# A change to a kernel

A Trainium2 kernel in raw Bass for eight cores. Each change is traced through the code before it is run; then its result is given, and at the end why.

## The inputs

From the reference program:

~~~python
D_MODEL = 1024
BATCH = 8
SEQ = 4096
DEPTH = 1
HEAD_DIM = 64
N_ATTN_HEADS = 8
N_GMLP_GROUPS = 8
D_ATTN = N_ATTN_HEADS * HEAD_DIM
D_GMLP = N_GMLP_GROUPS * HEAD_DIM
D_MIX = D_ATTN + D_GMLP
D_IN = 3 * D_ATTN + 2 * D_GMLP
DILATIONS = ((128, 1), (512, 4), (2048, 16))
ROPE_THETA = 500000.0
ROPE_DIM = HEAD_DIM // 4
CHUNK = 128
D_FF = 2816
CONV_WIDTH = 3
D_PLE = 256
LN_EPS = 1e-5
ALPHA = (2.0 * DEPTH) ** 0.25
BETA = (8.0 * DEPTH) ** -0.25
NEG_INF = -1e30
def setup_inputs(seed: int = 0) -> dict:
    key = jax.random.key(seed)
    ks = jax.random.split(key, 24)
    nrm = lambda k, shape, scale: jax.random.normal(k, shape, dtype=jnp.float32) * scale
    gain = lambda k, n: 1.0 + nrm(k, (DEPTH, n), 0.01)
    bias = lambda k, n: nrm(k, (DEPTH, n), 0.01)
    x = nrm(ks[0], (BATCH, SEQ, D_MODEL), 1.0)
    p = nrm(ks[1], (DEPTH, BATCH, SEQ, D_PLE), 1.0)
    offs = jax.random.randint(ks[2], (BATCH, 1), 0, 1024, dtype=jnp.int32)
    positions = offs + jnp.arange(SEQ, dtype=jnp.int32)[None, :]
    w_in = nrm(ks[3], (DEPTH, D_MODEL, D_IN), D_MODEL ** -0.5)
    col_scale = jnp.concatenate([jnp.ones((2 * D_ATTN,), jnp.float32),
                                 jnp.full((D_ATTN,), BETA, jnp.float32),
                                 jnp.ones((2 * D_GMLP,), jnp.float32)])
    w_in = w_in * col_scale
    return {
        "x": x,
        "p": p,
        "positions": positions,
        "w_in": w_in,
        "ln_z_g": gain(ks[4], D_GMLP),
        "ln_z_b": bias(ks[5], D_GMLP),
        "w_s": nrm(ks[6], (DEPTH, N_GMLP_GROUPS, CHUNK, CHUNK), CHUNK ** -0.5),
        "b_s": 1.0 + nrm(ks[7], (DEPTH, N_GMLP_GROUPS, CHUNK), 0.01),
        "w_o": nrm(ks[8], (DEPTH, D_MIX, D_MODEL), BETA * D_MIX ** -0.5),
        "ln1_g": gain(ks[9], D_MODEL),
        "ln1_b": bias(ks[10], D_MODEL),
        "w_ff_a": nrm(ks[11], (DEPTH, D_MODEL, D_FF), BETA * D_MODEL ** -0.5),
        "w_ff_b": nrm(ks[12], (DEPTH, D_MODEL, D_FF), BETA * D_MODEL ** -0.5),
        "conv_w": nrm(ks[13], (DEPTH, CONV_WIDTH, D_FF), CONV_WIDTH ** -0.5),
        "conv_b": bias(ks[14], D_FF),
        "w_ff_down": nrm(ks[15], (DEPTH, D_FF, D_MODEL), BETA * D_FF ** -0.5),
        "ln2_g": gain(ks[16], D_MODEL),
        "ln2_b": bias(ks[17], D_MODEL),
        "w_ple_gate": nrm(ks[18], (DEPTH, D_MODEL, D_MODEL), D_MODEL ** -0.5),
        "b_ple_gate": bias(ks[19], D_MODEL),
        "w_ple_in": nrm(ks[20], (DEPTH, D_PLE, D_MODEL), BETA * D_PLE ** -0.5),
        "ln3_g": gain(ks[21], D_MODEL),
        "ln3_b": bias(ks[22], D_MODEL),
    }
~~~

## The kernel

This version passes the check below. Parts that the changes do not touch are left out, as marked.

~~~python
import numpy as np
import concourse.bass as bass
import concourse.mybir as mybir
from concourse.bass_utils import run_bass_kernel_spmd
F32 = mybir.dt.float32
BF16 = mybir.dt.bfloat16
I32 = mybir.dt.int32
AF = mybir.ActivationFunctionType
ALU = mybir.AluOpType
S = 4096
D = 1024
DFF = 2816
NF = 22
DPLE = 256
ALPHA = float(2.0 ** 0.25)
EPS = 1e-5
PI = float(np.pi)
TWO_PI = float(2 * np.pi)
C1 = 6.28125
C2 = TWO_PI - C1
KB = 1024
NT = 8
NPT = 5
NR = 10
NCHUNK = 84
NW = 8
NACC = 64
class Tick:
    def __init__(self, nc, name):
        self.sem = nc.alloc_semaphore(name)
        self.n = 0
    def up(self, ins):
        ins.then_inc(self.sem, 1)
        self.n += 1
        return self.n
def attention_tiles():
    out = []
    for n16 in range(2):
        def tok(n, r):
            return slice(2048 * n + r, 2048 * (n + 1), 16)
        for u in range(n16 + 1):
            for j in range(4):
                out.append(dict(d=16, u=u, j=j, n16=n16,
                                blk=[(tok(n16 - u, 4 * j + i), tok(n16, 4 * j + i), None, None) for i in range(4)]))
        for w in range(4 * n16, 4 * n16 + 4):
            for u in range(2):
                blk = []
                for b in range(4):
                    n = 4 * w + b
                    if n >= u:
                        blk.append((slice(128 * (n - u), 128 * (n - u + 1)), slice(128 * n, 128 * (n + 1)), n - u,
                                    slice(128 * b, 128 * (b + 1))))
                out.append(dict(d=1, u=u, w=w, n16=n16, blk=blk))
            for u in range(2 if w else 1):
                blk = []
                for r in range(4):
                    blk.append((slice(512 * (w - u) + r, 512 * (w - u + 1), 4), slice(512 * w + r, 512 * (w + 1), 4),
                                4 * (w - u) + r, slice(r, 512, 4)))
                out.append(dict(d=4, u=u, w=w, n16=n16, blk=blk))
            out[-1]["last"] = True
    return out
def build():
    nc = bass.Bass("TRN2", target_bir_lowering=False)
    def din(name, shape, dt=F32):
        return nc.dram_tensor(name, list(shape), dt, kind="ExternalInput").ap()
# ... lines 66 to 78 left out
    LNP = ("ln1_g", "ln1_b", "ln2_g", "ln2_b", "ln3_g", "ln3_b", "b_ple_gate")
# ... lines 80 to 87 left out
    out_d = nc.dram_tensor("out", [S, D], F32, kind="ExternalOutput").ap()
    tape = nc.dram_tensor("tape", [NCHUNK, 128, D], BF16).ap()
    vscr = nc.dram_tensor("vscr", [S, 512], BF16).ap()
    rope_scr = nc.dram_tensor("rope_scr", [3, 8, S], F32).ap()
    def sb(name, shape, dt, off):
        assert off % 32 == 0, (name, off)
        return nc.alloc_sbuf_tensor_at(name, list(shape), dt, offset=int(off))
    ps = nc.alloc_psum_tensor("ps", [128, 8, 512], F32)
    psb = ps.bitcast(BF16)
    CC = sb("CC", [128, 8, S], BF16, 16 * KB)
# ... lines 98 to 101 left out
    lnst = sb("lnst", [128, 4, 2, 6], F32, c0 + 1312)
    zmv = sb("zmv", [128, 4, 4], F32, c0 + 1312 + 192)
    nhalf = sb("nhalf", [128, 1], F32, c0 + 1600)
    mvr = sb("mvr", [128, 3, 4, 4], F32, c0 + 1632)
    KT = sb("KT", [128, 4, S], BF16, 82 * KB)
    XT = [sb("XT%d" % i, [128, 8, 512], BF16, 114 * KB + 8 * KB * i) for i in range(3)]
# ... lines 108 to 116 left out
    TC = sb("TC", [128, 512], F32, 191 * KB)
    TS = sb("TS", [128, 512], F32, 193 * KB)
# ... lines 119 to 129 left out
    VB = [{d: sb("VB%d_%d" % (d, i), [128, 97, 64], BF16, 114 * KB + 37248 * i + 12416 * k)
           for k, d in enumerate((1, 4, 16))} for i in range(2)]
    PT16 = sb("PT16", [128, 2, 32, 128], BF16, 187 * KB)
    PT = [sb("PT%d" % i, [128, 2, 4, 128], BF16, 203 * KB + 2 * KB * i) for i in range(NPT)]
    rc = [sb("rc%d" % i, [128, 512], F32, 213 * KB + 2 * KB * i) for i in range(2)]
    t0 = 82 * KB
    lnp = {nm: sb("lnp_" + nm, [128, D], F32, t0 + 4 * KB * i) for i, nm in enumerate(LNP)}
    gtmp = [sb("gtmp0", [128, D], F32, 110 * KB), sb("gtmp1", [128, D], F32, 219 * KB + 128)]
    x1s = [sb("x1_0", [128, 4, D], F32, 114 * KB), sb("x1_1", [128, 4, D], F32, 151 * KB)]
    wog = [sb("wog%d" % i, [128, D], BF16, 130 * KB + 2 * KB * i) for i in range(8)]
    wple = [sb("wple%d" % i, [128, D], BF16, 146 * KB + 2 * KB * i) for i in range(2)]
    gT = sb("gT", [128, NF, 512], BF16, 167 * KB)
    pT = sb("pT_sb", [128, 2, 512], BF16, 189 * KB)
    ring = [sb("ring%d" % i, [128, D], BF16, 191 * KB + 2 * KB * i) for i in range(NR)]
    abuf = [sb("abuf%d" % i, [128, 520], F32, 211 * KB + 2080 * i) for i in range(2)]
    cacc = [sb("cacc%d" % i, [128, 512], F32, 215 * KB + 128 + 2 * KB * i) for i in range(2)]
    cw = sb("cw", [128, 3 * NF], F32, 223 * KB + 256)
    cb = sb("cb", [128, NF], F32, 223 * KB + 256 + 288)
    halo = sb("halo", [128, NF, 2], F32, 223 * KB + 256 + 384)
    G = attention_tiles()
    NG = len(G)
    def sem(name):
        return nc.alloc_semaphore(name)
    s_idf, s_masks, s_invf, s_perm = (sem(n) for n in ("idf_in", "masks_in", "invf_in", "perm_in"))
    s_wsf, s_lz = sem("wsf_in"), sem("z_params_in")
    s_pos, s_rr, s_sin = (sem(n) for n in ("pos_in", "rr_made", "sin_done"))
    s_rsc, s_tab = sem("rope_out"), sem("rope_in")
# ... lines 157 to 166 left out
    s_ones = sem("vb_ones")
    s_vb = [[sem("vb_in%d_%d" % (i, j)) for j in range(4)] for i in range(2)]
    s_sc, s_exp, s_mk, s_pv = (sem(n) for n in ("scored", "exped", "masked", "pv_done"))
    s_acc, s_rc, s_norm, s_d16 = (sem(n) for n in ("acc_done", "recip_done", "attn_done", "d16_used"))
    s_lnp, s_bpl = sem("lnp_in"), sem("bpl_in")
    s_cw, s_cb, s_halo0 = (sem(n) for n in ("cw_in", "cb_in", "halo_zero"))
    s_ring = [sem("ring_in%d" % i) for i in range(NR)]
    s_wog = [sem("wog_in%d" % i) for i in range(8)]
    s_wple = [sem("wple_in%d" % i) for i in range(2)]
    s_x = [[sem("x_in%d_%d" % (i, tt)) for tt in range(4)] for i in range(2)]
    s_pT = sem("pT_in")
    s_wo, s_x1a = sem("wo_done"), sem("x1_added")
    s_mv = [sem("ln%d_meanvar" % i) for i in (1, 2, 3)]
    s_rs = [sem("ln%d_rstd" % i) for i in (1, 2, 3)]
    s_aff = [sem("ln%d_done" % i) for i in (1, 2, 3)]
    s_tr1, s_tr2, s_ct1, s_ct2 = (sem(n) for n in ("x1_transposed", "x2_transposed", "x1T_copied", "x2T_copied"))
    s_a, s_b, s_ab, s_cc, s_c2, s_gl, s_gt = (sem(n) for n in (
        "a_done", "b_done", "a_copied", "conv_tap2", "conv_taps", "gelu_done", "gated"))
    s_dn, s_wd, s_x2 = (sem(n) for n in ("down_done", "down_chunk_used", "x2_added"))
    s_gp, s_pl, s_gb, s_th, s_gm, s_x3 = (sem(n) for n in (
        "gate_done", "ple_done", "gate_biased", "gate_tanh", "gate_times", "x3_added"))
    s_out = [sem("out%d" % tt) for tt in range(4)]
    PROJ = []
    for t8 in (0, 1):
        PROJ += [("u", t8, c) for c in range(4)] + [("z", t8, c) for c in range(4)] + [("v", t8, c) for c in range(4)]
# ... lines 192 to 194 left out
    PLACE = {key: i for i, key in enumerate(PROJ)}
    def p_tile(q):
        g = G[q % NG]
        if g["d"] == 16:
            b = 16 * g["u"] + 4 * g["j"]
            return PT16[:, :, b:b + 4, :]
        return PT[PTN[q] % NPT][:, :, 0:len(g["blk"]), :]
    PTN, PVN, WIN = {}, {}, {}
    for q in range(4 * NG):
        g = G[q % NG]
        if g["d"] != 16:
            PTN[q] = len(PTN)
            if "last" in g:
                WIN[q] = len(WIN)
            else:
                PVN[q] = len(PVN)
    PTQ = {n: q for q, n in PTN.items()}
    TR2 = (0, 1, 3, 5)
    GATE = (2, 4, 7, 10)
    PLE = (3, 5, 8, 11)
    WO = (13, 14, 16, 17)
    TR1 = (16, 17, 19, 20)
    NCU = 88
    def down_bank(tt):
        return 4 + 2 * tt if tt < 2 else 2 * tt - 4
    def ln_wait(eng, ln, w, tt):
        eng.wait_ge(s_aff[ln], 4 * w + tt + 1)
    def wo_round(w):
        return 0 if w <= 1 else 2 * (w - 1)
    def gate_round(w):
        return 2 * min(w, NW - 2) + 1
    def ring_wait(pe, m):
        pe.wait_ge(s_ring[m % NR], 16 * (m // NR + 1))
    def pe_program(pe):
        def project(key):
# ... lines 230 to 259 left out
        def rope_project(t8, j):
            pe.wait_ge(s_wqk[j], 16)
            pe.wait_ge(s_xT[t8 % 3], 16 * (t8 // 3 + 1))
            if t8:
                pe.wait_ge(s_rr1, 2 * (t8 - 1) + j + 1)
            for kc in range(8):
                ins = pe.matmul(ps[:, j, :], lhsT=wqk[j][:, 128 * kc:128 * (kc + 1)], rhs=XT[t8 % 3][:, kc, :],
                                start=(kc == 0), stop=(kc == 7))
            ins.then_inc(s_rp, 1)
        def spatial(i):
            if i == 0:
                pe.wait_ge(s_wsm, 1)
            pe.wait_ge(s_zn, i + 1)
            if i >= 2:
                pe.wait_ge(s_cg, i - 1)
            for gp in range(4):
                for hf in range(2):
                    g = 2 * gp + hf
                    ins = pe.matmul(ps[64 * hf:64 * (hf + 1), 6 + i % 2, 128 * gp:128 * (gp + 1)],
                                    lhsT=zn[i % 2][:, 64 * g:64 * (g + 1)], rhs=wsm[:, g, :], start=True, stop=True)
            ins.then_inc(s_sp, 1)
# ... lines 281 to 308 left out
        def qk(q):
            g = G[q % NG]
            hp = q // NG
            if q >= 2:
                pe.wait_ge(s_exp, q - 1)
            for i, b in enumerate(g["blk"]):
                for hh in range(2):
                    po = 64 * hh
                    ins = pe.matmul(ps[:, 2 * (q % 2) + hh, 128 * i:128 * (i + 1)], lhsT=KT[po:po + 64, hp, b[0]],
                                    rhs=CC[po:po + 64, hp, b[1]], start=True, stop=True)
            ins.then_inc(s_sc, 1)
        def values(hp, d, blk, hh):
            t = VB[hp % 2][d]
            i = 3 * blk if hh else 3 * blk + 2
            return t[:, i:i + 2, :].rearrange("p a b -> p (a b)")
        def vb_wait(hp, w):
            if w % 4 < 2:
                pe.wait_ge(s_vb[hp % 2][w // 4 * 2 + w % 4], 16 * 3 * (hp // 2 + 1))
# ... lines 327 to 359 left out
        LA = 2
# ... lines 361 to 366 left out
        def wo(w, tt, bank):
            i = 4 * w + tt
            for hf in range(2):
                for k in range(8):
                    if hf == 0:
                        pe.wait_ge(s_wog[k], 16 * (wo_round(w) + 1))
                    ins = pe.matmul(ps[:, bank + hf, :], lhsT=CC[:, k, 128 * i:128 * (i + 1)],
                                    rhs=wog[k][:, 512 * hf:512 * (hf + 1)], start=(k == 0), stop=(k == 7))
            ins.then_inc(s_wo, 1)
        def transposes(w, tt, ln, bank):
            ln_wait(pe, ln, w, tt)
            for k in range(8):
                ins = pe.transpose(out=ps[:, bank + k // 4, (k % 4) * 128:(k % 4 + 1) * 128],
                                   in_=x1s[w % 2][:, tt, 128 * k:128 * (k + 1)], identity=identf[:])
            ins.then_inc(s_tr1 if ln == 0 else s_tr2, 1)
        def gate(w, tt, bank):
            i = 4 * w + tt
            pe.wait_ge(s_ct2, i + 1)
            for hf in range(2):
                for k in range(8):
                    if hf == 0:
                        pe.wait_ge(s_wog[k], 16 * (gate_round(w) + 1))
                    ins = pe.matmul(ps[:, bank + hf, :], lhsT=CC[:, k, 128 * i:128 * (i + 1)],
                                    rhs=wog[k][:, 512 * hf:512 * (hf + 1)], start=(k == 0), stop=(k == 7))
            ins.then_inc(s_gp, 1)
        def ple(w, tt, bank):
            pe.wait_ge(s_pT, 16 * (w + 1))
            for hf in range(2):
                for k in range(2):
                    ins = pe.matmul(ps[:, bank + hf, :], lhsT=pT[:, k, 128 * tt:128 * (tt + 1)],
                                    rhs=wple[k][:, 512 * hf:512 * (hf + 1)], start=(k == 0), stop=(k == 1))
            ins.then_inc(s_pl, 1)
        def up(w, f, half):
            n = NF * w + f
            m = NCU * w + 2 * f + half
            ring_wait(pe, m)
            if f >= 2:
                if half == 0:
                    pe.wait_ge(s_cc, n - 1)
                else:
                    pe.wait_ge(s_gt, n - 1)
            elif w:
                pe.wait_ge(s_x2, 4 * (w - 1) + half + 3)
            for kc in range(8):
                ins = pe.matmul(ps[:, 2 * half + f % 2, :], lhsT=ring[m % NR][:, 128 * kc:128 * (kc + 1)],
                                rhs=CC[:, kc, 512 * w:512 * (w + 1)], start=(kc == 0), stop=(kc == 7))
            ins.then_inc(s_a if half == 0 else s_b, 1)
        def down(w, f, pair):
            ring_wait(pe, NCU * w + 44 + NF * pair + f)
            pe.wait_ge(s_gt, NF * w + f + 1)
            m = NCU * w + 44 + NF * pair + f
            for tt in (2 * pair, 2 * pair + 1):
                for hf in range(2):
                    ins = pe.matmul(ps[:, down_bank(tt) + hf, :], lhsT=gT[:, f, 128 * tt:128 * (tt + 1)],
                                    rhs=ring[m % NR][:, 512 * hf:512 * (hf + 1)], start=(f == 0), stop=(f == NF - 1))
                    if f == NF - 1 and hf == 1:
                        ins.then_inc(s_dn, 1)
            if f < NF - 1:
                ins.then_inc(s_wd, 1)
# ... lines 426 to 432 left out
        for tt in range(4):
# ... lines 434 to 436 left out
        for w in range(NW):
            pe.wait_ge(s_ct1, 4 * w + 4)
            for f in range(NF):
                up(w, f, 0)
                up(w, f, 1)
                if w:
# ... lines 443 to 446 left out
                    if f in TR2:
                        tt = TR2.index(f)
                        if tt == 0:
                            pe.wait_ge(s_x2, 4 * (w - 1) + 2)
                        else:
                            pe.wait_ge(s_ct2, 4 * (w - 1) + tt)
                        transposes(w - 1, tt, 1, 6)
                    if f in GATE:
                        tt = GATE.index(f)
                        if tt == 0:
                            pe.wait_ge(s_x2, 4 * (w - 1) + 1)
                        else:
                            pe.wait_ge(s_gm, 4 * (w - 1) + tt)
                        gate(w - 1, tt, 4)
                if w < NW - 1:
                    if f in WO:
                        tt = WO.index(f)
                        if tt:
                            pe.wait_ge(s_x1a, 4 * (w + 1) + tt)
                        elif w:
                            pe.wait_ge(s_gm, 4 * w)
                        wo(w + 1, tt, 4)
                    if f in TR1:
                        tt = TR1.index(f)
                        if tt:
                            pe.wait_ge(s_ct1, 4 * (w + 1) + tt)
                        elif w:
                            pe.wait_ge(s_ct2, 4 * w)
                        transposes(w + 1, tt, 0, 6)
            if w < NW - 1:
                pe.wait_ge(s_x1a, 4 * (w + 2))
                pe.wait_ge(s_ct1, 4 * (w + 2))
            else:
                pe.wait_ge(s_gm, 4 * w)
# ... lines 481 to 485 left out
            for f in range(NF):
                down(w, f, 1)
                if w == NW - 1:
                    if f == 9:
                        pe.wait_ge(s_x2, 4 * w + 2)
                        transposes(w, 0, 1, 6)
                    if f == 12:
# ... lines 493 to 505 left out
        ple(w, 1, 4)
        pe.wait_ge(s_x2, 4 * w + 4)
        gate(w, 2, 0)
        ple(w, 2, 2)
# ... lines 510 to 515 left out
    def act_program(act):
        for i in range(2):
            act.wait_ge(s_rr, i + 1)
            if i == 0:
                act.activation(out=rt[5][:], in_=rt[3][:], func=AF.Sin).then_inc(s_sin, 1)
                act.activation(out=rt[6][:], in_=rt[3][:], func=AF.Sin, scale=-1.0).then_inc(s_sin, 1)
            else:
                act.activation(out=rt[7][:], in_=rt[4][:], func=AF.Sin).then_inc(s_sin, 1)
        for m, (kind, t8, c) in enumerate(PROJ):
            bank = 2 + m % 4
            i = 4 * t8 + c
            act.wait_ge(s_pj, m + 1)
            if kind == "u":
                if t8:
                    act.wait_ge(s_cg, 4 * t8)
                act.activation(out=ug[:, c, :], in_=ps[:, bank, :], func=AF.Gelu).then_inc(s_ev, 1)
            elif kind == "z":
                if i >= 4:
                    act.wait_ge(s_zn, i - 3)
                act.activation(out=zg[i % 4][:], in_=ps[:, bank, :], func=AF.Gelu).then_inc(s_ev, 1)
            elif kind == "v":
                if i >= 2:
# ... lines 538 to 546 left out
        def exp(q):
# ... lines 548 to 553 left out
            elif PTN[q] >= NPT:
                old = PTQ[PTN[q] - NPT]
                if old in WIN:
                    act.wait_ge(s_acc, 2 * (WIN[old] + 1))
                else:
                    act.wait_ge(s_pv, PVN[old] + 1)
            act.activation(out=p_tile(q), in_=ps[:, 2 * (q % 2):2 * (q % 2) + 2, 0:128 * len(g["blk"])].rearrange(
                "p a (b c) -> p a b c", c=128), func=AF.Exp, scale=0.125).then_inc(s_exp, 1)
        def recip(q):
            win = WIN[q]
            r = rc[win % 2]
            if win >= 2:
                act.wait_ge(s_norm, 2 * (win - 1))
            for hh in range(2):
                dlo = 64 - 64 * hh
                act.wait_ge(s_acc, 2 * win + hh + 1)
                n = lnc.up(act.activation(out=r[dlo:dlo + 64, :], in_=ps[dlo:dlo + 64, 4 + 2 * (win % 2) + hh, :], func=AF.Ln))
                act.wait_ge(lnc.sem, n)
                act.activation(out=r[dlo:dlo + 64, :], in_=r[dlo:dlo + 64, :], func=AF.Exp, scale=-1.0).then_inc(s_rc, 1)
        for q in range(4 * NG + 2):
            if q < 4 * NG:
                exp(q)
            if q >= 2 and q - 2 in WIN:
                recip(q - 2)
        def copy_T(w, tt, tr, ct, bank):
            i = 4 * w + tt
            act.wait_ge(tr, i + 1)
            act.copy(out=CC[:, :, 128 * i:128 * (i + 1)],
                     in_=ps[:, bank:bank + 2, :].rearrange("p a (k c) -> p (a k) c", c=128)).then_inc(ct, 1)
        def tanh(w, tt):
            i = 4 * w + tt
            act.wait_ge(s_gb, i + 1)
            act.activation(out=gtmp[tt % 2][:], in_=gtmp[tt % 2][:], func=AF.Tanh, scale=0.5).then_inc(s_th, 1)
        ac = Tick(nc, "act_halo_chain")
        act.wait_ge(s_cw, 16)
        act.wait_ge(s_cb, 16)
        act.wait_ge(s_halo0, 1)
        for tt in range(4):
            copy_T(0, tt, s_tr1, s_ct1, 2 * tt)
        saved = ac.n
        for w in range(NW):
            for f in range(NF):
                if w and f - 1 in TR2:
                    copy_T(w - 1, TR2.index(f - 1), s_tr2, s_ct2, 6)
                if w < NW - 1 and f - 1 in TR1:
                    copy_T(w + 1, TR1.index(f - 1), s_tr1, s_ct1, 6)
                n = NF * w + f
                aj = f % 2
                if n >= 2:
                    act.wait_ge(s_c2, n - 1)
                act.wait_ge(ac.sem, saved)
                ac.up(act.copy(out=abuf[aj][:, 0:2], in_=halo[:, f, :]))
                act.wait_ge(s_a, n + 1)
                act.copy(out=abuf[aj][:, 2:514], in_=ps[:, f % 2, :]).then_inc(s_ab, 1)
                if n >= 2:
                    act.wait_ge(s_gt, n - 1)
                act.activation(out=cacc[aj][:], in_=ps[:, f % 2, :], func=AF.Identity,
                               scale=cw[:, 2 * NF + f:2 * NF + f + 1], bias=cb[:, f:f + 1]).then_inc(s_cc, 1)
                act.wait_ge(s_ab, n + 1)
                saved = ac.up(act.copy(out=halo[:, f, :], in_=abuf[aj][:, 512:514]))
                if w and f - 1 in GATE:
                    tanh(w - 1, GATE.index(f - 1))
                act.wait_ge(s_c2, n + 1)
                act.activation(out=cacc[aj][:], in_=cacc[aj][:], func=AF.Gelu).then_inc(s_gl, 1)
        for tt in range(4):
            copy_T(NW - 1, tt, s_tr2, s_ct2, 6)
            if tt:
                tanh(NW - 1, tt - 1)
        tanh(NW - 1, 3)
    def dve_program(dve):
        ch = Tick(nc, "dve_chain")
        dve.memset(halo[:], 0.0).then_inc(s_halo0, 1)
        dve.wait_ge(s_invf, 16)
        dve.wait_ge(s_pos, 16)
        n = ch.up(dve.tensor_copy(out=rt[0][:], in_=pos_i[:]))
        dve.wait_ge(ch.sem, n)
        n = ch.up(dve.tensor_scalar(out=rt[1][:], in0=rt[0][:], scalar1=invf[:, 0:1], scalar2=None, op0=ALU.mult))
        dve.wait_ge(ch.sem, n)
        for shifted in range(2):
            src, rr = rt[1 + shifted], rt[3 + shifted]
            if shifted:
                n = ch.up(dve.tensor_scalar(out=src[:], in0=rt[1][:], scalar1=PI / 2, scalar2=None, op0=ALU.add))
                dve.wait_ge(ch.sem, n)
            n = ch.up(dve.tensor_scalar(out=ki[:], in0=src[:], scalar1=1.0 / TWO_PI, scalar2=None, op0=ALU.mult))
            dve.wait_ge(ch.sem, n)
            n = ch.up(dve.scalar_tensor_tensor(out=rr[:], in0=ki[:], scalar=-C1, in1=src[:], op0=ALU.mult, op1=ALU.add))
            dve.wait_ge(ch.sem, n)
            n = ch.up(dve.scalar_tensor_tensor(out=rr[:], in0=ki[:], scalar=-C2, in1=rr[:], op0=ALU.mult, op1=ALU.add))
            dve.wait_ge(ch.sem, n)
            n = ch.up(dve.tensor_scalar(out=rt[0][:], in0=rr[:], scalar1=PI, scalar2=TWO_PI, op0=ALU.is_gt, op1=ALU.mult))
            dve.wait_ge(ch.sem, n)
            n = ch.up(dve.tensor_tensor(out=rr[:], in0=rr[:], in1=rt[0][:], op=ALU.subtract))
            dve.wait_ge(ch.sem, n)
            n = ch.up(dve.tensor_scalar(out=rt[0][:], in0=rr[:], scalar1=-PI, scalar2=TWO_PI, op0=ALU.is_lt, op1=ALU.mult))
            dve.wait_ge(ch.sem, n)
            n = ch.up(dve.tensor_tensor(out=rr[:], in0=rr[:], in1=rt[0][:], op=ALU.add))
            dve.wait_ge(ch.sem, n)
            n = ch.up(dve.tensor_scalar(out=rr[:], in0=rr[:], scalar1=PI, scalar2=-PI, op0=ALU.min, op1=ALU.max))
            dve.wait_ge(ch.sem, n)
            dve.tensor_copy(out=ki[:, 0:1], in_=rr[:, 0:1]).then_inc(s_rr, 1)
# ... lines 654 to 656 left out
        dve.tensor_tensor(out=wsm[:], in0=wsf[:], in1=mLU[:, 0, :].unsqueeze(1).broadcast_to([128, 8, 128]),
                          op=ALU.mult).then_inc(s_wsm, 1)
        def rope(t8, j):
            n = 2 * t8 + j
# ... lines 661 to 664 left out
            k = ch.up(dve.tensor_tensor(out=t2[0:64, :], in0=ps[64:128, j, :], in1=TS[64:128, :], op=ALU.mult))
            dve.tensor_tensor(out=t2[64:128, :], in0=ps[0:64, j, :], in1=TS[0:64, :], op=ALU.mult).then_inc(s_rr1, 1)
            dve.wait_ge(ch.sem, k)
            dve.wait_ge(s_rr1, n + 1)
            if t8 >= 2:
                dve.wait_ge(s_ev, PLACE[("qk", t8 - 2, 4 * j + 3)] + 1)
            dve.tensor_tensor(out=rqk[t8 % 2][j][:], in0=t1[:], in1=t2[:], op=ALU.add).then_inc(s_rope, 1)
        def z_stats(i):
            dve.wait_ge(s_ev, PLACE[("z", i // 4, i % 4)] + 1)
            if i:
                dve.wait_ge(s_zmv, i)
            if i >= 4:
                dve.wait_ge(s_zn, i - 3)
            n = ch.up(dve.bn_stats(out=lnst[:, 0, 0, :], in_=zg[i % 4][:]))
            dve.wait_ge(ch.sem, n)
            dve.bn_aggr(out=zmv[:, i % 4, 0:2], in_=lnst[:, 0, 0:1, :]).then_inc(s_zmv, 1)
        def z_affine(i):
            dve.wait_ge(s_zrs, i + 1)
            n = ch.up(dve.scalar_tensor_tensor(out=zg[i % 4][:], in0=zg[i % 4][:], scalar=zmv[:, i % 4, 0:1], in1=lzg[:],
                                               op0=ALU.subtract, op1=ALU.mult))
            if i >= 2:
                dve.wait_ge(s_sp, i - 1)
            dve.wait_ge(ch.sem, n)
            dve.scalar_tensor_tensor(out=zn[i % 2][:], in0=zg[i % 4][:], scalar=zmv[:, i % 4, 2:3], in1=lzb[:],
                                     op0=ALU.mult, op1=ALU.add).then_inc(s_zn, 1)
        def z_out(i):
            bank = 6 + i % 2
            t8, c = i // 4, i % 4
            dve.wait_ge(s_sp, i + 1)
            dve.wait_ge(s_ev, PLACE[("u", t8, 3)] + 1)
            n = ch.up(dve.tensor_tensor(out=ps[:, bank, :], in0=ps[:, bank, :], in1=bsb[:].rearrange("p a b -> p (a b)"),
                                        op=ALU.add))
            dve.wait_ge(ch.sem, n)
            dve.tensor_tensor(out=CC[:, 4:8, 128 * i:128 * (i + 1)], in0=ps[:, bank, :].rearrange("p (a b) -> p a b", b=128),
                              in1=ug[:, :, 128 * c:128 * (c + 1)], op=ALU.mult).then_inc(s_cg, 1)
        dve.wait_ge(s_lz, 16 * 10)
        for t8 in range(NT):
# ... lines 702 to 717 left out
        def mask(q):
            g = G[q % NG]
            n = len(g["blk"])
            dve.wait_ge(s_exp, q + 1)
            dve.tensor_tensor(out=p_tile(q), in0=p_tile(q),
                              in1=mLU[:, g["u"], :].unsqueeze(1).unsqueeze(1).broadcast_to([128, 2, n, 128]),
                              op=ALU.mult).then_inc(s_mk, 1)
        def attn_out(q):
            win = WIN[q]
            hp, w = win // 8, win % 8
            for hh in range(2):
                po = 64 * hh
                dve.wait_ge(s_rc, 2 * win + hh + 1)
                dve.tensor_tensor(out=CC[po:po + 64, hp, 512 * w:512 * (w + 1)], in0=ps[po:po + 64, 4 + 2 * (win % 2) + hh, :],
                                  in1=rc[win % 2][64 - po:128 - po, :], op=ALU.mult).then_inc(s_norm, 1)
        for q in range(4 * NG + 2):
            if q < 4 * NG:
                mask(q)
            if q >= 2 and q - 2 in WIN:
                attn_out(q - 2)
        def halves(ap):
            return ap.rearrange("p (a b) -> p a b", a=2)
        def meanvar(ln, w, tt, added):
            i = 4 * w + tt
            dve.wait_ge(added, i + 1)
            if i:
                dve.wait_ge(s_mv[ln], i)
            for c in range(2):
                n = ch.up(dve.bn_stats(out=lnst[:, ln, c, :], in_=x1s[w % 2][:, tt, 512 * c:512 * (c + 1)]))
            dve.wait_ge(ch.sem, n)
            if w:
                ln_wait(dve, ln, w - 1, tt)
            dve.bn_aggr(out=mvr[:, ln, tt, 0:2], in_=lnst[:, ln, 0:2, :]).then_inc(s_mv[ln], 1)
        def affine(ln, w, tt):
            x1 = x1s[w % 2]
            i = 4 * w + tt
            dve.wait_ge(s_rs[ln], i + 1)
            dve.wait_ge(s_mv[ln], i + 1)
            n = ch.up(dve.scalar_tensor_tensor(out=x1[:, tt, :], in0=x1[:, tt, :], scalar=mvr[:, ln, tt, 0:1],
                                               in1=lnp["ln%d_g" % (ln + 1)][:], op0=ALU.subtract, op1=ALU.mult))
            dve.wait_ge(ch.sem, n)
            dve.scalar_tensor_tensor(out=x1[:, tt, :], in0=x1[:, tt, :], scalar=mvr[:, ln, tt, 2:3],
                                     in1=lnp["ln%d_b" % (ln + 1)][:], op0=ALU.mult, op1=ALU.add).then_inc(s_aff[ln], 1)
        def add1(w, tt, bank):
            x1 = x1s[w % 2]
            dve.wait_ge(s_x[w % 2][tt], 16 * (w // 2 + 1))
            dve.wait_ge(s_wo, 4 * w + tt + 1)
            dve.scalar_tensor_tensor(out=halves(x1[:, tt, :]), in0=halves(x1[:, tt, :]), scalar=ALPHA,
                                     in1=ps[:, bank:bank + 2, :], op0=ALU.mult, op1=ALU.add).then_inc(s_x1a, 1)
        def add2(w, tt):
            x1 = x1s[w % 2]
            dve.wait_ge(s_dn, 4 * w + tt + 1)
            ln_wait(dve, 0, w, tt)
            dve.scalar_tensor_tensor(out=halves(x1[:, tt, :]), in0=halves(x1[:, tt, :]), scalar=ALPHA,
                                     in1=ps[:, down_bank(tt):down_bank(tt) + 2, :], op0=ALU.mult, op1=ALU.add).then_inc(s_x2, 1)
        def gate_bias(w, tt, bank):
            i = 4 * w + tt
            dve.wait_ge(s_gp, i + 1)
            if i >= 2:
                dve.wait_ge(s_x3, i - 1)
            dve.tensor_tensor(out=halves(gtmp[tt % 2][:]), in0=ps[:, bank:bank + 2, :], in1=halves(lnp["b_ple_gate"][:]),
                              op=ALU.add).then_inc(s_gb, 1)
        def gate_times(w, tt, bank):
            i = 4 * w + tt
            gt = gtmp[tt % 2]
            dve.wait_ge(s_th, i + 1)
            dve.wait_ge(s_pl, i + 1)
            dve.scalar_tensor_tensor(out=halves(gt[:]), in0=halves(gt[:]), scalar=1.0, in1=ps[:, bank:bank + 2, :],
                                     op0=ALU.add, op1=ALU.mult).then_inc(s_gm, 1)
        def add3(w, tt):
            i = 4 * w + tt
            x1 = x1s[w % 2]
            dve.wait_ge(s_gm, i + 1)
            ln_wait(dve, 1, w, tt)
            dve.wait_ge(s_tr2, i + 1)
            dve.scalar_tensor_tensor(out=x1[:, tt, :], in0=x1[:, tt, :], scalar=2.0 * ALPHA, in1=gtmp[tt % 2][:],
                                     op0=ALU.mult, op1=ALU.add).then_inc(s_x3, 1)
        dve.wait_ge(s_cw, 16)
        dve.wait_ge(s_lnp, 16 * 6)
        for tt in range(4):
            add1(0, tt, 2 * tt)
            meanvar(0, 0, tt, s_x1a)
            if tt:
                affine(0, 0, tt - 1)
        affine(0, 0, 3)
        for w in range(NW):
            if w == 1:
                dve.wait_ge(s_bpl, 16)
            for f in range(NF):
                n = NF * w + f
                aj = f % 2
                if w:
                    if f == 0:
                        add2(w - 1, 2)
                        add2(w - 1, 3)
                    if f - 1 in GATE:
                        gate_bias(w - 1, GATE.index(f - 1), 4)
                    if f - 1 in PLE:
                        gate_times(w - 1, PLE.index(f - 1), 4)
                if w < NW - 1 and f - 1 in WO:
                    add1(w + 1, WO.index(f - 1), 4)
                dve.wait_ge(s_ab, n + 1)
                dve.wait_ge(s_cc, n + 1)
                k = ch.up(dve.scalar_tensor_tensor(out=cacc[aj][:], in0=abuf[aj][:, 1:513], scalar=cw[:, NF + f:NF + f + 1],
                                                   in1=cacc[aj][:], op0=ALU.mult, op1=ALU.add))
                dve.wait_ge(ch.sem, k)
                dve.scalar_tensor_tensor(out=cacc[aj][:], in0=abuf[aj][:, 0:512], scalar=cw[:, f:f + 1], in1=cacc[aj][:],
                                         op0=ALU.mult, op1=ALU.add).then_inc(s_c2, 1)
                if w:
                    if f == 0:
                        meanvar(1, w - 1, 2, s_x2)
                    if f == 1:
                        affine(1, w - 1, 2)
                        meanvar(1, w - 1, 3, s_x2)
                    if f == 2:
                        affine(1, w - 1, 3)
                    if f - 2 in PLE:
                        affine(2, w - 1, PLE.index(f - 2))
                    if f - 1 in PLE:
                        add3(w - 1, PLE.index(f - 1))
                        meanvar(2, w - 1, PLE.index(f - 1), s_x3)
                if w < NW - 1 and f - 2 in WO:
                    affine(0, w + 1, WO.index(f - 2))
                if w < NW - 1 and f - 1 in WO:
                    meanvar(0, w + 1, WO.index(f - 1), s_x1a)
                dve.wait_ge(s_gl, n + 1)
                dve.wait_ge(s_b, n + 1)
                if f == 0 and w:
                    dve.wait_ge(s_dn, 4 * w)
                dve.tensor_tensor(out=gT[:, f, :], in0=cacc[aj][:], in1=ps[:, 2 + f % 2, :], op=ALU.mult).then_inc(s_gt, 1)
            add2(w, 0)
            meanvar(1, w, 0, s_x2)
            add2(w, 1)
            affine(1, w, 0)
            meanvar(1, w, 1, s_x2)
            affine(1, w, 1)
        w = NW - 1
        gate_bias(w, 0, 4)
        gate_times(w, 0, 4)
        add3(w, 0)
        meanvar(2, w, 0, s_x3)
        add2(w, 2)
        meanvar(1, w, 2, s_x2)
        add2(w, 3)
        affine(1, w, 2)
        meanvar(1, w, 3, s_x2)
        gate_bias(w, 1, 4)
        affine(1, w, 3)
        affine(2, w, 0)
        gate_times(w, 1, 4)
        add3(w, 1)
        meanvar(2, w, 1, s_x3)
        gate_bias(w, 2, 0)
        affine(2, w, 1)
        gate_times(w, 2, 2)
        add3(w, 2)
        meanvar(2, w, 2, s_x3)
        gate_bias(w, 3, 4)
        affine(2, w, 2)
        gate_times(w, 3, 0)
        add3(w, 3)
        meanvar(2, w, 3, s_x3)
        affine(2, w, 3)
    def pool_program(pool):
        pool.dma_start(out=perm[:], in_=perm_d).then_inc(s_perm, 16)
        for j in range(2):
            pool.dma_start(out=wqk[j][:], in_=wqk_d[j]).then_inc(s_wqk[j], 16)
        def load_xT(t8):
            if t8 >= 3:
                pool.wait_ge(s_xfree, t8 - 2)
            pool.dma_start(out=XT[t8 % 3][:], in_=xT_d[:, 512 * t8:512 * (t8 + 1)].rearrange("(k p) t -> p k t", p=128)
                           ).then_inc(s_xT[t8 % 3], 16)
        load_xT(0)
        for c in range(4):
# ... lines 892 to 899 left out
        load_xT(2)
        pc = Tick(nc, "pool_chain")
        n = pc.up(pool.memset(nhalf[:], -0.5))
        pool.wait_ge(pc.sem, n)
        made = 0
        def convert(count):
            nonlocal made
            for m in range(made, made + count):
                pool.dma_start(out=tape[m], in_=wch_d[m]).then_inc(s_tape[m % 4], 16)
            made += count
        for t8 in range(NT):
            if 2 <= t8 < NT - 1:
                load_xT(t8 + 1)
            for i in range(4 * t8, 4 * t8 + 4):
                pool.wait_ge(s_zmv, i + 1)
                n = pc.up(pool.tensor_scalar(out=zmv[:, i % 4, 1:2], in0=zmv[:, i % 4, 1:2], scalar1=EPS, scalar2=None, op0=ALU.add))
                pool.wait_ge(pc.sem, n)
                pool.tensor_tensor(out=zmv[:, i % 4, 2:3], in0=zmv[:, i % 4, 1:2], in1=nhalf[:], op=ALU.pow).then_inc(s_zrs, 1)
            if t8:
                convert(6)
        pool.wait_ge(s_pj, len(PROJ))
        for i in range(2):
            if i:
                pool.wait_ge(s_cg, 32)
            for d in (1, 4, 16):
                pool.memset(VB[i][d][:, 0:97:3, :], 1.0).then_inc(s_ones, 1)
        convert(14)
        for hp in range(2):
            pool.wait_ge(s_acc, 16 * hp + 8)
            convert(14)
        def rstd(ln, w, tt):
            i = 4 * w + tt
            pool.wait_ge(s_mv[ln], i + 1)
            n = pc.up(pool.tensor_scalar(out=mvr[:, ln, tt, 1:2], in0=mvr[:, ln, tt, 1:2],
                                         scalar1=EPS * (4.0 if ln == 2 else 1.0), scalar2=None, op0=ALU.add))
            pool.wait_ge(pc.sem, n)
            pool.tensor_tensor(out=mvr[:, ln, tt, 2:3], in0=mvr[:, ln, tt, 1:2], in1=nhalf[:],
                               op=ALU.pow).then_inc(s_rs[ln], 1)
        def load_p(w):
            pool.dma_start(out=pT[:], in_=pT_d[:, 512 * w:512 * (w + 1)].rearrange("(k p) t -> p k t", p=128)).then_inc(s_pT, 16)
        pool.wait_ge(s_norm, 64)
        load_p(0)
        for tt in range(4):
            rstd(0, 0, tt)
        for w in range(NW):
            if w:
                for tt in range(4):
# ... lines 947 to 959 left out
        for tt in (1, 2, 3):
            rstd(2, NW - 1, tt)
    def sp_program(sp):
# ... lines 963 to 979 left out
        def load_tables(t8):
            cs = slice(512 * t8, 512 * (t8 + 1))
            if t8:
                sp.wait_ge(s_rope, 2 * t8)
            sp.dma_start(out=TC[:], in_=rope_scr[2][:, cs].unsqueeze(0).broadcast_to([16, 8, 512])).then_inc(s_tab, 16)
            sp.dma_start(out=TS[0:64, :], in_=rope_scr[0][:, cs].unsqueeze(0).broadcast_to([8, 8, 512])).then_inc(s_tab, 16)
            sp.dma_start(out=TS[64:128, :], in_=rope_scr[1][:, cs].unsqueeze(0).broadcast_to([8, 8, 512])).then_inc(s_tab, 16)
# ... lines 987 to 1004 left out
            def blocks(d, lo, n):
                return vb[d][:, 3 * lo:3 * (lo + n), :].rearrange("p (b e) c -> p b (e c)", e=3)[:, :, 64:192]
# ... lines 1007 to 1014 left out
        def load_x(w, tt):
            i = 4 * w + tt
            sp.dma_start(out=x1s[w % 2][:, tt, :], in_=x_d[128 * i:128 * (i + 1), :]).then_inc(s_x[w % 2][tt], 16)
        def store(w, tt):
            i = 4 * w + tt
            ln_wait(sp, 2, w, tt)
            sp.dma_start(out=out_d[128 * i:128 * (i + 1), :], in_=x1s[w % 2][:, tt, :]).then_inc(s_out[tt], 16)
        def load_wo():
            for k in range(8):
                sp.dma_start(out=wog[k][:], in_=tape[k]).then_inc(s_wog[k], 16)
        def load_wg():
            for k in range(8):
                sp.dma_start(out=wog[k][:], in_=tape[74 + k]).then_inc(s_wog[k], 16)
        def ring_load(m):
            w, c = divmod(m, NCU)
            if m >= NR:
# ... lines 1031 to 1039 left out
                else:
                    sp.wait_ge(s_a, NF * uw + uc // 2 + 1)
            sp.dma_start(out=ring[m % NR][:], in_=tape[8 + (c if c < 66 else c - NF)]).then_inc(s_ring[m % NR], 16)
        sp.wait_ge(s_acc, 48)
        for i in range(4):
            sp.wait_ge(s_tape[i], 16 * (NCHUNK // 4))
        load_wo()
        for tt in range(4):
            load_x(0, tt)
        for nm in LNP[:6]:
            sp.dma_start(out=lnp[nm][:], in_=ln_d[nm][0, :].partition_broadcast(128)).then_inc(s_lnp, 16)
        for k in range(2):
            sp.dma_start(out=wple[k][:], in_=tape[82 + k]).then_inc(s_wple[k], 16)
        sp.wait_ge(s_norm, 64)
        for m in range(NR):
            ring_load(m)
        sp.dma_start(out=lnp[LNP[6]][:], in_=ln_d[LNP[6]][0, :].partition_broadcast(128)).then_inc(s_bpl, 16)
        for tt in range(4):
            load_x(1, tt)
# ... lines 1059 to 1081 left out
        for tt in range(4):
            store(NW - 1, tt)
        for tt in range(4):
# ... lines 1085 to 1087 left out
        def _(pe):
            pe_program(pe)
        @block.scalar
        def _(act):
            act_program(act)
        @block.vector
        def _(dve):
            dve_program(dve)
        @block.gpsimd
        def _(pool):
            pool_program(pool)
        @block.sync
        def _(sp):
            sp_program(sp)
    return nc
def _consts():
    j = np.arange(128)[:, None]
    i = np.arange(128)[None, :]
    maskL = (j <= i).astype(np.float32)
    maskU = (j >= i).astype(np.float32)
    ident = np.eye(128, dtype=np.float32)
    inv8 = np.float32(500000.0) ** (-(np.arange(0, 16, 2, dtype=np.float32)) / np.float32(16.0))
    invf = np.ascontiguousarray(np.tile(inv8, 16)[:, None].astype(np.float32))
    return ident, maskL, maskU, invf
def _prep_shared(inp):
    f = lambda a: np.ascontiguousarray(np.asarray(a, dtype=np.float32))
    w_in = f(inp["w_in"][0])
    def by_rows(w):
        return np.ascontiguousarray(w.reshape(8, 128, 128).transpose(1, 0, 2).reshape(128, D))
    rope_cols = np.array([h * 64 + half * 8 + i for half in range(2) for h in range(8) for i in range(8)])
    wqk = [by_rows(w_in[:, rope_cols]), by_rows(w_in[:, 512 + rope_cols])]
    keep = np.tile(np.arange(64) >= 16, 2)
# ... lines 1120 to 1155 left out
_NC_CACHE = {}
# ... lines 1157 to 1174 left out
~~~

## The check

Each version is built for the chip and then run in the instruction-level simulator with its race detector on. The run must end, and the outputs must be finite and agree with the reference within bounds. A version can fail by a data race, a semaphore race, a deadlock, NaN or inf, wrong values, a read of memory that it has not written, or a refusal by the build. The simulator fills memory that was never written with NaN and refuses most reads of bytes that still belong to an earlier tile.

## Change 1, to the kernel above

~~~diff
--- before.py
+++ after.py
@@ -21,7 +21,7 @@
 KB = 1024
 NT = 8
 NPT = 5
-NR = 10
+NR = 9
 NCHUNK = 84
 NW = 8
 NACC = 64
@@ -141,6 +141,7 @@
     gT = sb("gT", [128, NF, 512], BF16, 167 * KB)
     pT = sb("pT_sb", [128, 2, 512], BF16, 189 * KB)
     ring = [sb("ring%d" % i, [128, D], BF16, 191 * KB + 2 * KB * i) for i in range(NR)]
+    junk = sb("junk", [128, D], BF16, 209 * KB)
     abuf = [sb("abuf%d" % i, [128, 520], F32, 211 * KB + 2080 * i) for i in range(2)]
     cacc = [sb("cacc%d" % i, [128, 512], F32, 215 * KB + 128 + 2 * KB * i) for i in range(2)]
     cw = sb("cw", [128, 3 * NF], F32, 223 * KB + 256)
@@ -176,7 +177,8 @@
     s_x = [[sem("x_in%d_%d" % (i, tt)) for tt in range(4)] for i in range(2)]
     s_pT = sem("pT_in")
     s_wo, s_x1a = sem("wo_done"), sem("x1_added")
-    s_mv = [sem("ln%d_meanvar" % i) for i in (1, 2, 3)]
+    s_nm = [sem("ln%d_mean" % i) for i in (1, 2, 3)]
+    s_mv = [sem("ln%d_squares" % i) for i in (1, 2, 3)]
     s_rs = [sem("ln%d_rstd" % i) for i in (1, 2, 3)]
     s_aff = [sem("ln%d_done" % i) for i in (1, 2, 3)]
     s_tr1, s_tr2, s_ct1, s_ct2 = (sem(n) for n in ("x1_transposed", "x2_transposed", "x1T_copied", "x2T_copied"))
@@ -580,16 +582,27 @@
             act.wait_ge(tr, i + 1)
             act.copy(out=CC[:, :, 128 * i:128 * (i + 1)],
                      in_=ps[:, bank:bank + 2, :].rearrange("p a (k c) -> p (a k) c", c=128)).then_inc(ct, 1)
+        def squares(ln, w, tt):
+            act.wait_ge(s_nm[ln], 4 * w + tt + 1)
+            if order:
+                act.wait_ge(s_mv[order[-1][0]], order[-1][1])
+            order.append((ln, 4 * w + tt + 1))
+            act.activation(out=junk[:], in_=x1s[w % 2][:, tt, :], func=AF.Square, bias=mvr[:, ln, tt, 0:1],
+                           accum_out=mvr[:, ln, tt, 1:2]).then_inc(s_mv[ln], 1)
         def tanh(w, tt):
             i = 4 * w + tt
             act.wait_ge(s_gb, i + 1)
             act.activation(out=gtmp[tt % 2][:], in_=gtmp[tt % 2][:], func=AF.Tanh, scale=0.5).then_inc(s_th, 1)
         ac = Tick(nc, "act_halo_chain")
+        order = []
         act.wait_ge(s_cw, 16)
         act.wait_ge(s_cb, 16)
         act.wait_ge(s_halo0, 1)
         for tt in range(4):
-            copy_T(0, tt, s_tr1, s_ct1, 2 * tt)
+            squares(0, 0, tt)
+            if tt:
+                copy_T(0, tt - 1, s_tr1, s_ct1, 2 * tt - 2)
+        copy_T(0, 3, s_tr1, s_ct1, 6)
         saved = ac.n
         for w in range(NW):
             for f in range(NF):
@@ -615,11 +628,24 @@
                     tanh(w - 1, GATE.index(f - 1))
                 act.wait_ge(s_c2, n + 1)
                 act.activation(out=cacc[aj][:], in_=cacc[aj][:], func=AF.Gelu).then_inc(s_gl, 1)
+                if w and f < 2:
+                    squares(1, w - 1, 2 + f)
+                if w and f - 1 in PLE:
+                    squares(2, w - 1, PLE.index(f - 1))
+                if w < NW - 1 and f - 1 in WO:
+                    squares(0, w + 1, WO.index(f - 1))
+            squares(1, w, 0)
+            squares(1, w, 1)
         for tt in range(4):
+            if tt == 2:
+                squares(1, NW - 1, 2)
+                squares(1, NW - 1, 3)
             copy_T(NW - 1, tt, s_tr2, s_ct2, 6)
             if tt:
                 tanh(NW - 1, tt - 1)
+                squares(2, NW - 1, tt - 1)
         tanh(NW - 1, 3)
+        squares(2, NW - 1, 3)
     def dve_program(dve):
         ch = Tick(nc, "dve_chain")
         dve.memset(halo[:], 0.0).then_inc(s_halo0, 1)
@@ -737,24 +763,16 @@
                 attn_out(q - 2)
         def halves(ap):
             return ap.rearrange("p (a b) -> p a b", a=2)
-        def meanvar(ln, w, tt, added):
-            i = 4 * w + tt
-            dve.wait_ge(added, i + 1)
-            if i:
-                dve.wait_ge(s_mv[ln], i)
-            for c in range(2):
-                n = ch.up(dve.bn_stats(out=lnst[:, ln, c, :], in_=x1s[w % 2][:, tt, 512 * c:512 * (c + 1)]))
-            dve.wait_ge(ch.sem, n)
+        def sum_of(ln, w, tt):
             if w:
                 ln_wait(dve, ln, w - 1, tt)
-            dve.bn_aggr(out=mvr[:, ln, tt, 0:2], in_=lnst[:, ln, 0:2, :]).then_inc(s_mv[ln], 1)
+            return mvr[:, ln, tt, 3:4]
         def affine(ln, w, tt):
             x1 = x1s[w % 2]
             i = 4 * w + tt
             dve.wait_ge(s_rs[ln], i + 1)
-            dve.wait_ge(s_mv[ln], i + 1)
             n = ch.up(dve.scalar_tensor_tensor(out=x1[:, tt, :], in0=x1[:, tt, :], scalar=mvr[:, ln, tt, 0:1],
-                                               in1=lnp["ln%d_g" % (ln + 1)][:], op0=ALU.subtract, op1=ALU.mult))
+                                               in1=lnp["ln%d_g" % (ln + 1)][:], op0=ALU.add, op1=ALU.mult))
             dve.wait_ge(ch.sem, n)
             dve.scalar_tensor_tensor(out=x1[:, tt, :], in0=x1[:, tt, :], scalar=mvr[:, ln, tt, 2:3],
                                      in1=lnp["ln%d_b" % (ln + 1)][:], op0=ALU.mult, op1=ALU.add).then_inc(s_aff[ln], 1)
@@ -763,13 +781,15 @@
             dve.wait_ge(s_x[w % 2][tt], 16 * (w // 2 + 1))
             dve.wait_ge(s_wo, 4 * w + tt + 1)
             dve.scalar_tensor_tensor(out=halves(x1[:, tt, :]), in0=halves(x1[:, tt, :]), scalar=ALPHA,
-                                     in1=ps[:, bank:bank + 2, :], op0=ALU.mult, op1=ALU.add).then_inc(s_x1a, 1)
+                                     in1=ps[:, bank:bank + 2, :], op0=ALU.mult, op1=ALU.add,
+                                     accum_out=sum_of(0, w, tt)).then_inc(s_x1a, 1)
         def add2(w, tt):
             x1 = x1s[w % 2]
             dve.wait_ge(s_dn, 4 * w + tt + 1)
             ln_wait(dve, 0, w, tt)
             dve.scalar_tensor_tensor(out=halves(x1[:, tt, :]), in0=halves(x1[:, tt, :]), scalar=ALPHA,
-                                     in1=ps[:, down_bank(tt):down_bank(tt) + 2, :], op0=ALU.mult, op1=ALU.add).then_inc(s_x2, 1)
+                                     in1=ps[:, down_bank(tt):down_bank(tt) + 2, :], op0=ALU.mult, op1=ALU.add,
+                                     accum_out=sum_of(1, w, tt)).then_inc(s_x2, 1)
         def gate_bias(w, tt, bank):
             i = 4 * w + tt
             dve.wait_ge(s_gp, i + 1)
@@ -791,12 +811,11 @@
             ln_wait(dve, 1, w, tt)
             dve.wait_ge(s_tr2, i + 1)
             dve.scalar_tensor_tensor(out=x1[:, tt, :], in0=x1[:, tt, :], scalar=2.0 * ALPHA, in1=gtmp[tt % 2][:],
-                                     op0=ALU.mult, op1=ALU.add).then_inc(s_x3, 1)
+                                     op0=ALU.mult, op1=ALU.add, accum_out=sum_of(2, w, tt)).then_inc(s_x3, 1)
         dve.wait_ge(s_cw, 16)
         dve.wait_ge(s_lnp, 16 * 6)
         for tt in range(4):
             add1(0, tt, 2 * tt)
-            meanvar(0, 0, tt, s_x1a)
             if tt:
                 affine(0, 0, tt - 1)
         affine(0, 0, 3)
@@ -824,59 +843,45 @@
                 dve.scalar_tensor_tensor(out=cacc[aj][:], in0=abuf[aj][:, 0:512], scalar=cw[:, f:f + 1], in1=cacc[aj][:],
                                          op0=ALU.mult, op1=ALU.add).then_inc(s_c2, 1)
                 if w:
-                    if f == 0:
-                        meanvar(1, w - 1, 2, s_x2)
                     if f == 1:
                         affine(1, w - 1, 2)
-                        meanvar(1, w - 1, 3, s_x2)
                     if f == 2:
                         affine(1, w - 1, 3)
                     if f - 2 in PLE:
                         affine(2, w - 1, PLE.index(f - 2))
                     if f - 1 in PLE:
                         add3(w - 1, PLE.index(f - 1))
-                        meanvar(2, w - 1, PLE.index(f - 1), s_x3)
                 if w < NW - 1 and f - 2 in WO:
                     affine(0, w + 1, WO.index(f - 2))
-                if w < NW - 1 and f - 1 in WO:
-                    meanvar(0, w + 1, WO.index(f - 1), s_x1a)
                 dve.wait_ge(s_gl, n + 1)
                 dve.wait_ge(s_b, n + 1)
                 if f == 0 and w:
                     dve.wait_ge(s_dn, 4 * w)
                 dve.tensor_tensor(out=gT[:, f, :], in0=cacc[aj][:], in1=ps[:, 2 + f % 2, :], op=ALU.mult).then_inc(s_gt, 1)
             add2(w, 0)
-            meanvar(1, w, 0, s_x2)
             add2(w, 1)
             affine(1, w, 0)
-            meanvar(1, w, 1, s_x2)
             affine(1, w, 1)
         w = NW - 1
         gate_bias(w, 0, 4)
         gate_times(w, 0, 4)
         add3(w, 0)
-        meanvar(2, w, 0, s_x3)
         add2(w, 2)
-        meanvar(1, w, 2, s_x2)
         add2(w, 3)
         affine(1, w, 2)
-        meanvar(1, w, 3, s_x2)
         gate_bias(w, 1, 4)
         affine(1, w, 3)
         affine(2, w, 0)
         gate_times(w, 1, 4)
         add3(w, 1)
-        meanvar(2, w, 1, s_x3)
         gate_bias(w, 2, 0)
         affine(2, w, 1)
         gate_times(w, 2, 2)
         add3(w, 2)
-        meanvar(2, w, 2, s_x3)
         gate_bias(w, 3, 4)
         affine(2, w, 2)
         gate_times(w, 3, 0)
         add3(w, 3)
-        meanvar(2, w, 3, s_x3)
         affine(2, w, 3)
     def pool_program(pool):
         pool.dma_start(out=perm[:], in_=perm_d).then_inc(s_perm, 16)
@@ -927,11 +932,17 @@
         for hp in range(2):
             pool.wait_ge(s_acc, 16 * hp + 8)
             convert(14)
+        def mean(ln, w, tt):
+            i = 4 * w + tt
+            pool.wait_ge((s_x1a, s_x2, s_x3)[ln], i + 1)
+            pool.tensor_scalar(out=mvr[:, ln, tt, 0:1], in0=mvr[:, ln, tt, 3:4], scalar1=-1.0 / D, scalar2=None,
+                               op0=ALU.mult).then_inc(s_nm[ln], 1)
         def rstd(ln, w, tt):
             i = 4 * w + tt
+            mean(ln, w, tt)
             pool.wait_ge(s_mv[ln], i + 1)
-            n = pc.up(pool.tensor_scalar(out=mvr[:, ln, tt, 1:2], in0=mvr[:, ln, tt, 1:2],
-                                         scalar1=EPS * (4.0 if ln == 2 else 1.0), scalar2=None, op0=ALU.add))
+            n = pc.up(pool.tensor_scalar(out=mvr[:, ln, tt, 1:2], in0=mvr[:, ln, tt, 1:2], scalar1=1.0 / D,
+                                         scalar2=EPS * (4.0 if ln == 2 else 1.0), op0=ALU.mult, op1=ALU.add))
             pool.wait_ge(pc.sem, n)
             pool.tensor_tensor(out=mvr[:, ln, tt, 2:3], in0=mvr[:, ln, tt, 1:2], in1=nhalf[:],
                                op=ALU.pow).then_inc(s_rs[ln], 1)
~~~

### Trace

1. Hunks, in order.
 - `NR` 10→9, and `junk` at 209 KB ([128, D] BF16).
 - New `s_nm`; `s_mv` renamed, now incremented by ACT.
 - ACT gains `squares`, the list `order`, and calls in the prologue, the f loop, the window end and the tail. It reads `x1s` and `mvr` column 0, and writes `junk` and `mvr` column 1.
 - DVE loses `meanvar`. `add1`, `add2` and `add3` gain `accum_out` into `mvr` column 3. `affine` drops its `s_mv` wait and uses `ALU.add`.
 - Pool gains `mean` (column 3 → column 0); `rstd` divides by D.

2. Space. `ring[8]` covers 207–209 KB, `junk` 209–211 KB, and `abuf[0]` starts at 211 KB. Nothing overlaps among these. `junk` takes the old `ring[9]` slot, which in attention is `PT[3]` (203+6 = 209 KB). Can `squares(0, 0, 0)` write it while attention still uses it? It waits `s_nm[0]`≥1, from Pool after `pool.wait_ge(s_norm, 64)` and `s_x1a`≥1. `s_norm` 64 follows the last `s_acc`, hence the last PV read, and DVE's masks precede its `attn_out`. Closed.

3. Ring of nine. PE waits `s_ring[m % NR]` for 16*(m//NR+1): m=0 → slot 0, 16; m=9 → slot 0, 32; m=703 → slot 1, 16*79. Loads use the same `m % NR`, and the prologue loads `range(NR)`. The release waits in `ring_load` and SP's interleaving of stores and `wog` loads are left out in part. The visible branch waits `s_a` by `NF * uw + uc // 2 + 1`, derived from an old chunk rather than from a literal 10. SP runs one chunk less ahead; no printed line shows that this closes a cycle.

4. Operand legality and values. `mvr` is [128,3,4,4], so column 3 exists and was unused by layer norm. `accum_out` is fp32 [128,1] in SBUF on DVE and ACT. Pool touches only `mvr`, not PSUM. Each add has one PSUM input at most. ACT computes func(scale*in+bias), per the Trainium skill's ScalarE page, with an fp32 accumulator along the free dimension. With bias column 0 = -sum/1024, Square gives (x-mean)², and column 1 is its sum. `rstd` makes sum/1024 + EPS (×4 for ln 2), then power -0.5. `affine` adds column 0, now the negative mean. The signs agree. The skill does not say whether DVE's scalar_tensor_tensor takes an accumulator with a two-part free pattern [2,512]; it describes accumulator outputs only in general. A small build risk stays.

5. First writer of each column. Column 3: the add. Column 0: `mean` after `(s_x1a, s_x2, s_x3)[ln]`≥i+1. Column 1: `squares` after `s_nm[ln]`≥i+1. Column 2: `rstd` after `s_mv[ln]`≥i+1. All are written before they are read. `sum_of` emits its wait while the arguments are evaluated, so before the add itself.

6. Reuse in the next window. For w=1, tt=0 the add waits `s_aff[ln]`≥1. That follows `s_rs`, which follows `s_mv`, `s_nm` and Pool's read of column 3. Columns 0, 1 and 2 are rewritten only after that add, so every old reader is done. For `x1s`, `affine` overwrites in place after `s_rs`, which follows the ACT read. The removed waits on `added` guarded DVE's read of its own add; the new chain add → Pool → ACT → Pool → `affine` replaces them. Dropping `s_mv` from `affine` costs nothing, since Pool waited for it before `s_rs`. `lnst` is left to `z_stats`, whose chain is unchanged.

7. Same-engine hazards on ACT. Consecutive `squares` both write `junk`. `act.wait_ge(s_mv[order[-1][0]], order[-1][1])` waits for the previous one: (0,1), then (0,2), and so on across ln. Only ACT increments `s_mv`, in that order. `order = []` stands before the first call. Closed.

8. Prologue deadlock? DVE: add1(0), add1(1), affine(0), add1(2). ACT: squares(0), squares(1), copy_T(0), squares(2). squares(1) needs only add1(1), before affine(0). Pool's four `rstd(0, 0, tt)` match that order. copy_T(0) needs affine(0), whose squares are earlier. No cycle.

9. Middle window, say w=3. ACT f=0: squares(1,2,2) needs add2(2,2), at DVE f=0's top; affine(1,2,2) comes at DVE f=1. ACT f=1 then has squares(1,2,3) for DVE f=2. ACT f=4: squares(2,2,0) needs add3(2,0) at DVE f=4, issued before that iteration's `s_gl` wait, while Gelu is already issued ahead of the square. Its tanh is at ACT f=3 and transpose (2,0) at PE f=0. ACT f=14: squares(0,4,0) needs add1(4,0) at DVE f=14, from wo at PE f=13; affine follows at DVE f=15, and copy_T(4,0) at ACT f=17. No later ACT work is required by any of them.

10. Window end. ACT blocks in squares(1,w,0) until add2(w,0), which needs down pair 0. PE's entry waits `s_ct1` 4*(w+2), whose last copy is at ACT f=21, already passed. Gating finishes before DVE reaches add2. No cycle.

11. Pool order. Much of it is left out. In the old DVE program each meanvar inside the loop followed the previous affine, so the rstd order there was forced: 1(2), 1(3), 2(0..3), 0(0..3), 1(0), 1(1). That equals ACT's order of squares. The exception is window 7, where meanvar(2,7,0), meanvar(1,7,2) and affine(1,7,2) leave the place of rstd(2,7,0) open. ACT now does squares(2,7,0) first, at tt=1, then (1,7,2) and (1,7,3). If Pool ran rstd(1,7,2) first, it would wait for ACT while ACT waited for `s_nm[2]`: a hang. The printed closing loop `for tt in (1, 2, 3)` takes tile 0 out of the run, which fits rstd(2,7,0) sitting earlier, ahead of the ln-1 pair. That is an indication rather than proof.

12. Rest of the tail. squares(2,7,0) needs add3(7,0), before add2(7,2) on DVE. squares(1,7,2) and (1,7,3) need add2(7,2) and add2(7,3), both before affine(1,7,2). copy_T(7,2) then has its affine, and tanh(7,1) its gate_bias. squares(2,7,1) follows add3(7,1), and affine(2,7,1) comes after. gate_bias(7,3) needs add3(7,2), before affine(2,7,2). No cycle.

13. Weighing. No race, wrong value or unwritten read was found. Ranked remaining risks: the unseen Pool order in window 7 and SP's order with nine slots (hang), then the accumulator form at the build. The riskiest new access is ACT's read of `x1s` and write of column 1 against `affine`, closed by `pool.wait_ge(s_mv[ln], i + 1)` before `s_rs`. The forecast is a pass.

Verdict before the run: it passes the check (chance of passing: 77 in 100).

### Result

The version passed the check. It also gave the right result on a Trainium2 chip.

## Why change 1 passed

A near version deadlocked:

~~~text
DeadlockException: Deadlock detected!
simulate(): machine quiescent with 5 timeline(s) still parked — deadlock:
  Core 0: PL waits for ACT, ACT waits for PL.
  Core 0: PL is stuck at I-23014 (EventSemaphore, just before kernel.py:943): ln2_squares (Sem202) is 31 and must be >= 32. ACT I-18602 (Activation, kernel.py:590) would add 1, but comes 5 instructions after I-18597, where ACT is stuck.
  Core 0: ACT is stuck at I-18597 (EventSemaphore, just before kernel.py:590): ln3_mean (Sem200) is 29 and must be >= 30. PL I-23019 (TensorScalarPtr, kernel.py:937) would add 1, but comes 5 instructions after I-23014, where PL is stuck; 2 more instructions would add to it.
[cut]
~~~

From that version to this one:

~~~diff
--- before.py
+++ after.py
@@ -638,6 +638,7 @@
             squares(1, w, 1)
         for tt in range(4):
-            if tt >= 2:
-                squares(1, NW - 1, tt)
+            if tt == 2:
+                squares(1, NW - 1, 2)
+                squares(1, NW - 1, 3)
             copy_T(NW - 1, tt, s_tr2, s_ct2, 6)
             if tt:
~~~

The easiest break is the last window's tail, where ACT and Pool must take layer-norm tiles in the same order. Pool's `rstd` calls `mean`, then blocks on `pool.wait_ge(s_mv[ln], i + 1)`; ACT's `squares` blocks on `s_nm[ln]`. Both queues run in program order, so opposite orders lock. That rule comes from the code and the message.

Pool's closing loop, `for tt in (1, 2, 3)`, runs `rstd(2, NW - 1, tt)` last, so rstd(1,7,3) precedes mean(2,7,1). The passing lines

`if tt == 2:` `squares(1, NW - 1, 2)` `squares(1, NW - 1, 3)`

put both ln-2 squares before squares(2,7,1), which is later in the same trip.

The near version's `if tt >= 2:` left squares(1,7,3) to the trip tt=3, after squares(2,7,1). Its message shows exactly this. Pool, at I-23014, needs ln2_squares 32 (tile index 31, so (7,3)), which ACT's I-18602 would supply. ACT, at I-18597, needs ln3_mean 30 (index 29, so (7,1)), which Pool's I-23019 would supply. The "2 more" additions are tiles 2 and 3.

`affine(1, w, 3)` precedes add3(7,1) in DVE order and itself waits for rstd(1,7,3); in the passing version ACT runs squares(1,7,3) before squares(2,7,1), so there DVE adds no cycle.

The trace in hindsight. The forecast was right. Steps 11 and 12 decided it, naming the Pool and ACT order in window 7. Step 11 looked at rstd(2,7,0), and neither step compared Pool's rstd(1,7,3) with mean(2,7,1), the pair that locked nearby.

Step 12 is false: "gate_bias(7,3) needs add3(7,2)". `dve.wait_ge(s_x3, i - 1)` with i=31 asks for 30, which is add3(7,1); add3(7,2) only stands earlier in DVE's program order.

Step 4 is false: "Pool touches only `mvr`". `rstd` also reads `nhalf`, in SBUF.

Step 13 is wrong to set ACT's "write of column 1 against `affine`": `affine` reads columns 0 and 2, and the reader of column 1 is Pool's `rstd`, which the same wait on `s_mv` orders.

Step 3 (`ring_load`) and step 11 (Pool order) rested on left-out lines. The pass settles the accumulator form at the build, nine slots in the simulator, and Pool's place for rstd(2,7,0). The near run shows it too: ln2_squares reached 31, so squares(2,7,0), earlier on ACT, had passed.

To carry over. When a per-tile reduction is split so that two in-order engines wait on each other for every tile, list both engines' tile orders through the irregular tail and check that they agree wherever one engine's step blocks on the other's.
